# Move the forget-gate arithmetic and the decayed query/key products of the mixing phase from the Vector engine to GpSimd, with two new semaphores

A Trainium2 kernel in raw Bass, reviewed for correctness before it was run.

## The reference

~~~python
import jax, jax.numpy as jnp
from jax import lax
import numpy as np
D_MODEL = 1024
BATCH = 1
SEQ = 1024
DEPTH = 2
DEC_BATCH = 1
DEC_SEQ = 32
PAST_LEN = 1024
CHUNK = 64
N_META = 16
Q_BLOCK = 128
GROUP_W = D_MODEL // 4
D_MIX = 4 * GROUP_W
H_A = 4
DK_A = GROUP_W // H_A
DV_A = GROUP_W // H_A
H_B = 4
HD_B = GROUP_W // H_B
FOX_BIAS_MEAN = 2.0
H_C = 4
HD_C = GROUP_W // H_C
H_IDX = 8
D_IDX = 32
TOP_K_MAX = 256
IDX_SCALE = (H_IDX * D_IDX) ** -0.5
H_D = 4
HD_D = GROUP_W // H_D
ROPE_BASE = 10000.0
EPS = 1e-6
SPLIT_SIZES = (
    GROUP_W, GROUP_W, GROUP_W, GROUP_W,
    GROUP_W, GROUP_W, GROUP_W, H_B, GROUP_W,
    GROUP_W, HD_C, HD_C, GROUP_W, H_IDX * D_IDX, D_IDX, H_IDX,
    GROUP_W, GROUP_W, GROUP_W, GROUP_W,
)
N_IN = sum(SPLIT_SIZES)
kernel_name = 'hymba_hgrn2_fox_dsa_retnet_stream'
def _rms(x, g):
    xf = x.astype(jnp.float32)
    y = xf * lax.rsqrt(jnp.mean(xf * xf, axis=-1, keepdims=True) + EPS)
    return (y * g.astype(jnp.float32)).astype(x.dtype)
def _head_rms(o):
    of = o.astype(jnp.float32)
    return (of * lax.rsqrt(jnp.mean(of * of, axis=-1, keepdims=True) + EPS)).astype(o.dtype)
def _rope(x, pos):
    half = x.shape[-1] // 2
    inv = ROPE_BASE ** (-jnp.arange(half, dtype=jnp.float32) / half)
    ang = pos.astype(jnp.float32)[:, None] * inv[None, :]
    cos = jnp.cos(ang)[None, :, None, :]
    sin = jnp.sin(ang)[None, :, None, :]
    x1 = x[..., :half].astype(jnp.float32)
    x2 = x[..., half:].astype(jnp.float32)
    return jnp.concatenate([x1 * cos - x2 * sin, x1 * sin + x2 * cos], axis=-1).astype(x.dtype)
def _ret_log_gamma():
    return jnp.log(1.0 - 2.0 ** (-5.0 - jnp.arange(H_D, dtype=jnp.float32)))
def _project(xn, w_in, fox_b, lb, log_gamma, pos):
    B, T, _ = xn.shape
    dt = xn.dtype
    split_idx = [int(i) for i in np.cumsum(SPLIT_SIZES)[:-1]]
    (aq, af, ai, ag, bq, bk, bv, bf, bg, cq, ck, cv, cg, ciq, cik, ciw,
     dq, dk, dv, dg) = jnp.split(xn @ w_in, split_idx, axis=-1)
    heads = lambda t, h: t.reshape(B, T, h, -1)
    f_a = lb + (1.0 - lb) * jax.nn.sigmoid(af.astype(jnp.float32))
    mix_a = (heads(aq, H_A), heads((1.0 - f_a).astype(dt), H_A), heads(ai, H_A),
             heads(jnp.log(f_a), H_A))
    logf_b = jax.nn.log_sigmoid(bf.astype(jnp.float32) + fox_b.astype(jnp.float32))
    mix_b = (heads(bq, H_B), heads(bk, H_B), heads(bv, H_B), logf_b)
    mix_c = (heads(cq, H_C), ck, cv, heads(ciq, H_IDX), cik, ciw)
    q_d = _rope(heads(dq, H_D), pos)
    k_d = _rope(heads(dk, H_D), pos) * (HD_D ** -0.5)
    logf_d = jnp.broadcast_to(log_gamma[:, None], (B, T, H_D, HD_D))
    mix_d = (q_d, k_d, heads(dv, H_D), logf_d)
    return mix_a, mix_b, mix_c, mix_d, (ag, bg, cg, dg)
def _gla(q, k, v, logf, s0, block):
    B, T, H, DK = q.shape
    DV = v.shape[-1]
    n = T // block
    f32 = jnp.float32
    def blocks(a):
        return jnp.moveaxis(a.reshape((B, n, block) + a.shape[2:]), 1, 0)
    causal = jnp.tril(jnp.ones((block, block), bool))[None, :, :, None, None]
    def step(S, inp):
        qb, kb, vb, gb = (t.astype(f32) for t in inp)
        b = jnp.cumsum(gb, axis=1)
        inter = jnp.einsum('bthk,bhkv->bthv', qb * jnp.exp(b), S)
        decay = jnp.exp(jnp.where(causal, b[:, :, None] - b[:, None, :], -jnp.inf))
        att = jnp.einsum('bthk,bshk,btshk->bhts', qb, kb, decay)
        intra = jnp.einsum('bhts,bshv->bthv', att, vb)
        b_end = b[:, -1]
        S_new = jnp.exp(b_end)[..., None] * S + jnp.einsum(
            'bshk,bshv->bhkv', kb * jnp.exp(b_end[:, None] - b), vb)
        return S_new, inter + intra
    S, o = lax.scan(step, s0.astype(f32), (blocks(q), blocks(k), blocks(v), blocks(logf)))
    o = jnp.moveaxis(o, 0, 1).reshape(B, T, H, DV)
    return o.astype(v.dtype), S
def _gla_prompt(q, k, v, logf):
    B, _, H, DK = q.shape
    s0 = jnp.zeros((B, H, DK, v.shape[-1]), jnp.float32)
    m = N_META
    o_m, s_m = _gla(q[:, :m], k[:, :m], v[:, :m], logf[:, :m], s0, m)
    o_r, s_r = _gla(q[:, m:], k[:, m:], v[:, m:], logf[:, m:], s_m, CHUNK)
    return jnp.concatenate([o_m, o_r], axis=1), s_r
def _spans(length):
    return [(0, N_META)] + [(s, s + Q_BLOCK) for s in range(N_META, length, Q_BLOCK)]
def _fox_attend(q, k, v, c_q, c_k, pos_q, pos_k):
    s = jnp.einsum('bqhd,bkhd->bhqk', q, k).astype(jnp.float32) * (HD_B ** -0.5)
    s = s + (jnp.swapaxes(c_q, 1, 2)[..., :, None] - jnp.swapaxes(c_k, 1, 2)[..., None, :])
    s = jnp.where((pos_k[None, :] <= pos_q[:, None])[None, None], s, -jnp.inf)
    p = jax.nn.softmax(s, axis=-1).astype(v.dtype)
    return jnp.einsum('bhqk,bkhd->bqhd', p, v)
def _fox_prompt(q, k, v, logf):
    L = q.shape[1]
    c = jnp.cumsum(logf.astype(jnp.float32), axis=1)
    pos = jnp.arange(L)
    outs = [_fox_attend(q[:, s:e], k[:, :e], v[:, :e], c[:, s:e], c[:, :e], pos[s:e], pos[:e])
            for s, e in _spans(L)]
    return jnp.concatenate(outs, axis=1)
def _dsa_attend(q, k, v, iq, ik, iw, cid_q, cid_k, k_top):
    sc = jnp.einsum('bqhd,bkd->bqhk', iq, ik).astype(jnp.float32)
    score = jnp.einsum('bqhk,bqh->bqk', jax.nn.relu(sc), iw.astype(jnp.float32)) * IDX_SCALE
    adm = cid_k[None, :] <= cid_q[:, None]
    score = jnp.where(adm[None], score, -jnp.inf)
    kk = min(k_top, k.shape[1])
    _, sel = lax.top_k(score, kk)
    gather = jax.vmap(lambda a, i: a[i])
    k_sel = gather(k, sel)
    v_sel = gather(v, sel)
    valid = cid_k[sel] <= cid_q[None, :, None]
    s = jnp.einsum('bqhd,bqsd->bqhs', q, k_sel).astype(jnp.float32) * (HD_C ** -0.5)
    s = jnp.where(valid[:, :, None, :], s, -jnp.inf)
    p = jax.nn.softmax(s, axis=-1).astype(v.dtype)
    return jnp.einsum('bqhs,bqsd->bqhd', p, v_sel)
def _dsa_prompt(q, k, v, iq, ik, iw):
    L = q.shape[1]
    cid = jnp.concatenate([jnp.full((N_META,), -1, jnp.int32),
                           jnp.arange(L - N_META, dtype=jnp.int32) // CHUNK])
    k_top = min(TOP_K_MAX, (L - N_META) // 4)
    outs = [_dsa_attend(q[:, s:e], k[:, :e], v[:, :e], iq[:, s:e], ik[:, :e], iw[:, s:e],
                        cid[s:e], cid[:e], k_top)
            for s, e in _spans(L)]
    return jnp.concatenate(outs, axis=1)
def _merge(o_a, o_b, o_c, o_d, gates, w_out, g_post):
    B, T = o_a.shape[:2]
    flat = lambda o: o.reshape(B, T, GROUP_W)
    ag, bg, cg, dg = gates
    y = jnp.concatenate([flat(_head_rms(o_a)) * jax.nn.silu(ag),
                         flat(o_b) * jax.nn.silu(bg),
                         flat(o_c) * jax.nn.silu(cg),
                         flat(_head_rms(o_d)) * jax.nn.silu(dg)], axis=-1)
    return _rms(y @ w_out, g_post)
def setup_inputs(seed: int = 0) -> dict:
    key = jax.random.key(seed)
    ks = jax.random.split(key, 17)
    nrm = lambda k, s, scale=1.0: jax.random.normal(k, s, jnp.float32) * scale
    return {
        'x_prompt': nrm(ks[0], (BATCH, SEQ, D_MODEL)),
        'x_sample': nrm(ks[1], (DEC_BATCH, DEC_SEQ, D_MODEL)),
        'state_hgrn': nrm(ks[2], (DEPTH, DEC_BATCH, H_A, DK_A, DV_A), 0.5),
        'cache_fox_k': nrm(ks[3], (DEPTH, DEC_BATCH, PAST_LEN, H_B, HD_B)),
        'cache_fox_v': nrm(ks[4], (DEPTH, DEC_BATCH, PAST_LEN, H_B, HD_B)),
        'cache_fox_logf': jax.nn.log_sigmoid(FOX_BIAS_MEAN + nrm(ks[5], (DEPTH, DEC_BATCH, PAST_LEN, H_B))),
        'cache_dsa_k': nrm(ks[6], (DEPTH, DEC_BATCH, PAST_LEN, HD_C)),
        'cache_dsa_v': nrm(ks[7], (DEPTH, DEC_BATCH, PAST_LEN, HD_C)),
        'cache_dsa_idx_k': nrm(ks[8], (DEPTH, DEC_BATCH, PAST_LEN, D_IDX)),
        'state_ret': nrm(ks[9], (DEPTH, DEC_BATCH, H_D, HD_D, HD_D), 0.5),
        'meta_tokens': nrm(ks[10], (N_META, D_MODEL)),
        'w_in': nrm(ks[11], (DEPTH, D_MODEL, N_IN), D_MODEL ** -0.5),
        'w_out': nrm(ks[12], (DEPTH, D_MIX, D_MODEL), D_MIX ** -0.5),
        'fox_bias': FOX_BIAS_MEAN + nrm(ks[13], (DEPTH, H_B), 0.5),
        'hgrn_lb': nrm(ks[14], (DEPTH, H_A * DK_A), 0.5),
        'norm_pre': 1.0 + nrm(ks[15], (DEPTH, D_MODEL), 0.05),
        'norm_post': 1.0 + nrm(ks[16], (DEPTH, D_MODEL), 0.05),
    }
def reference(x_prompt, x_sample, state_hgrn, cache_fox_k, cache_fox_v, cache_fox_logf,
              cache_dsa_k, cache_dsa_v, cache_dsa_idx_k, state_ret, meta_tokens, w_in, w_out,
              fox_bias, hgrn_lb, norm_pre, norm_post):
    dt = x_prompt.dtype
    sm = jax.nn.softmax(hgrn_lb.astype(jnp.float32), axis=0)
    lbs = jnp.cumsum(sm, axis=0) - sm[0:1]
    log_gamma = _ret_log_gamma()
    B = x_prompt.shape[0]
    xp = jnp.concatenate([jnp.broadcast_to(meta_tokens.astype(dt)[None], (B, N_META, D_MODEL)),
                          x_prompt], axis=1)
    xs = x_sample
    Lp = xp.shape[1]
    T = xs.shape[1]
    past = cache_fox_k.shape[2]
    pos_p = jnp.arange(Lp) - N_META
    pos_s = past + jnp.arange(T)
    pos_all = jnp.arange(past + T)
    cid_all = pos_all // CHUNK
    k_top_s = min(TOP_K_MAX, (past + T) // 4)
    ph, pfk, pfv, pfl, pck, pcv, pci, pr = [], [], [], [], [], [], [], []
    sh, sfk, sfv, sfl, sck, scv, sci, sr = [], [], [], [], [], [], [], []
    for l in range(DEPTH):
        xn = _rms(xp, norm_pre[l])
        mix_a, mix_b, mix_c, mix_d, gates = _project(xn, w_in[l], fox_bias[l], lbs[l], log_gamma, pos_p)
        o_a, st_a = _gla_prompt(*mix_a)
        q_b, k_b, v_b, lf_b = mix_b
        o_b = _fox_prompt(q_b, k_b, v_b, lf_b)
        q_c, k_c, v_c, iq_c, ik_c, iw_c = mix_c
        o_c = _dsa_prompt(q_c, k_c, v_c, iq_c, ik_c, iw_c)
        o_d, st_d = _gla_prompt(*mix_d)
        xp = xp + _merge(o_a, o_b, o_c, o_d, gates, w_out[l], norm_post[l])
        ph.append(st_a); pfk.append(k_b); pfv.append(v_b); pfl.append(lf_b)
        pck.append(k_c); pcv.append(v_c); pci.append(ik_c); pr.append(st_d)
        xn = _rms(xs, norm_pre[l])
        mix_a, mix_b, mix_c, mix_d, gates = _project(xn, w_in[l], fox_bias[l], lbs[l], log_gamma, pos_s)
        o_a, st_a = _gla(*mix_a, state_hgrn[l], T)
        q_b, k_b, v_b, lf_b = mix_b
        kb_all = jnp.concatenate([cache_fox_k[l], k_b], axis=1)
        vb_all = jnp.concatenate([cache_fox_v[l], v_b], axis=1)
        c_all = jnp.cumsum(jnp.concatenate([cache_fox_logf[l].astype(jnp.float32), lf_b], axis=1), axis=1)
        o_b = _fox_attend(q_b, kb_all, vb_all, c_all[:, past:], c_all, pos_s, pos_all)
        q_c, k_c, v_c, iq_c, ik_c, iw_c = mix_c
        kc_all = jnp.concatenate([cache_dsa_k[l], k_c], axis=1)
        vc_all = jnp.concatenate([cache_dsa_v[l], v_c], axis=1)
        ic_all = jnp.concatenate([cache_dsa_idx_k[l], ik_c], axis=1)
        o_c = _dsa_attend(q_c, kc_all, vc_all, iq_c, ic_all, iw_c, cid_all[past:], cid_all, k_top_s)
        o_d, st_d = _gla(*mix_d, state_ret[l], T)
        xs = xs + _merge(o_a, o_b, o_c, o_d, gates, w_out[l], norm_post[l])
        sh.append(st_a); sfk.append(k_b); sfv.append(v_b); sfl.append(lf_b)
        sck.append(k_c); scv.append(v_c); sci.append(ik_c); sr.append(st_d)
    y_prompt = xp[:, N_META:]
    y_sample = xs
    st = lambda xs_list: jnp.stack(xs_list, axis=0).astype(dt)
    hgrn_p, fox_k_p, fox_v_p, fox_logf_p = st(ph), st(pfk), st(pfv), st(pfl)
    dsa_k_p, dsa_v_p, dsa_idx_k_p, ret_p = st(pck), st(pcv), st(pci), st(pr)
    hgrn_s, fox_k_s, fox_v_s, fox_logf_s = st(sh), st(sfk), st(sfv), st(sfl)
    dsa_k_s, dsa_v_s, dsa_idx_k_s, ret_s = st(sck), st(scv), st(sci), st(sr)
    return (y_prompt, y_sample,
            hgrn_p, fox_k_p, fox_v_p, fox_logf_p, dsa_k_p, dsa_v_p, dsa_idx_k_p, ret_p,
            hgrn_s, fox_k_s, fox_v_s, fox_logf_s, dsa_k_s, dsa_v_s, dsa_idx_k_s, ret_s)
_drawn_inputs = setup_inputs
def setup_inputs(seed=0):
    import zlib
    import numpy as np
    out = dict(_drawn_inputs(seed))
    spreads = {}
    factors = {}
    for name, (base, spread) in spreads.items():
        noise = np.random.default_rng([zlib.crc32(name.encode()), seed]).standard_normal(out[name].shape)
        drawn = base * np.exp(spread * noise) if base else spread * noise
        out[name] = __import__('jax').numpy.asarray(drawn.astype(out[name].dtype))
    for name, factor in factors.items():
        out[name] = (out[name] * factor).astype(out[name].dtype)
    return out
~~~

## The kernel before

This version passed the check below.

Parts that the change does not touch are left out, as marked.

~~~python
from contextlib import ExitStack
import numpy as np
import concourse.bass as bass
from concourse import mybir
F32, BF16, U8, I32 = mybir.dt.float32, mybir.dt.bfloat16, mybir.dt.uint8, mybir.dt.int32
ALU = mybir.AluOpType
ACT = mybir.ActivationFunctionType
X = mybir.AxisListType.X
P = 128
D, DEPTH, SEQ, NS, META, PAST = 1024, 2, 1024, 32, 16, 1024
H, HD = 4, 64
NI, DI = 8, 32
TOP = 256
EPS = 1e-6
BIG = 1e30
NT = 1 + SEQ // P
CH = D // P
HALF = 64
SMETA = HALF - META
NCACHE = PAST // P
N_IN = 4012
AQ, AF, AI, AG, BQ, BK, BV, BF, BG = 0, 256, 512, 768, 1024, 1280, 1536, 1792, 1796
CQ, CK, CV, CG, CIQ, CIK, CIW, DQ, DK, DV, DG = 2052, 2308, 2372, 2436, 2692, 2948, 2980, 2988, 3244, 3500, 3756
GROUPS = [(CIQ, DQ)] + [(c, min(c + 512, CIQ)) for c in range(BQ, CIQ, 512)] + [(c, c + 512) for c in (*range(0, BQ, 512), *range(DQ, N_IN, 512))]
NG = len(GROUPS)
NIX = DQ - CIQ
G_ATT = 1 + -(-(CIQ - BQ) // 512)
def width(t):
    return HALF + P * t
SW = PAST + NS
# ... lines 31 to 104 left out
def encoder(nc, ins, outs, cf_d, cb_d, cm_d, cf_at, cb_at, cm_at):
# ... lines 106 to 109 left out
    res_d = nc.dram_tensor("residual", (NT * P, D), F32, kind="Internal").ap()
    prj_d = nc.dram_tensor("projected", (NT * P, N_IN), F32, kind="Internal").ap()
# ... lines 112 to 114 left out
    with ctx:
        def sb(name, shape, dt=F32):
            return ctx.enter_context(nc.sbuf_tensor(name, shape, dt))
        all_sems = []
        def sem(name):
            s = ctx.enter_context(nc.semaphore(name))
            all_sems.append(s)
            return s
        NKA = 5
# ... lines 124 to 143 left out
        ARENA = 21900
# ... lines 145 to 160 left out
        WMAX = width(NT - 1)
        UNITS = ["s"] + list(range(2, NT))
# ... lines 163 to 186 left out
        KA = [cn([H, HD + 1]) for _ in range(NKA)]
        QA = [cn([H, HD + 1]) for _ in range(2)]
        QT = [cn([H, P]) for _ in range(4)]
# ... lines 190 to 197 left out
        ARENA_MIX = ARENA - 3584
        cx = carve(arena, ARENA_MIX)
        LA = [cx([3, 256]) for _ in range(2)]
        LD = [cx([3, 256]) for _ in range(2)]
        LG = [cx([4, 256]) for _ in range(2)]
        XR = [cx([D]) for _ in range(3)]
# ... lines 204 to 206 left out
        QKA = cx([2, 2 * P])
        QKD = cx([2, 2 * P])
        dl = [cx([2 * P]) for _ in range(2)]
        E = [cx([2 * P]) for _ in range(2)]
        split = cx([4, 4 * P // 2])
        QFA, QFD = cx([2, 2, P]), cx([2, 2, P])
        QL = [split[:, i, :].rearrange("p (g e n) -> p g e n", g=2, e=2) for i in range(2)]
        KL = [split[:, 2 + i, :] for i in range(2)]
        Y = cx([4, 256])
# ... lines 216 to 248 left out
        ps = ctx.enter_context(nc.psum_tensor("ps", [P, 8 * 512], F32))
# ... lines 250 to 253 left out
        IJ = [(u, h) for u in UNITS for h in range(NI)]
        tile_of = lambda u: 0 if u == "s" else u
        UNIT_GROUPS = [["s"]] + [[t + 4, t] for t in range(NT - 5)] + [[NT - 1]]
        AU = [(m, u) for m in ("fox", "dsa") for group in UNIT_GROUPS for u in group]
        AJ = [(m, u, h) for m in ("fox", "dsa") for group in UNIT_GROUPS for h in (range(H) if group != ["s"] else [0]) for u in group]
        group_of = {(m, u): (m, i) for m in ("fox", "dsa") for i, group in enumerate(UNIT_GROUPS) for u in group}
        DSA_TILES = {"s": NCACHE + 1, "p": NT}
        KS = {mu: [] for mu in AU}
# ... lines 262 to 265 left out
        KSL = [k for mu in AU for k in KS[mu]]
        FKS = [k for k in KSL if k[0] == "fox"]
# ... lines 268 to 282 left out
        IT = [("c", 0), ("c", 1), ("k", 0), ("k", 1), ("k", 2)] + [("q", u) for u in UNITS]
# ... lines 284 to 314 left out
        AT = []
# ... lines 316 to 338 left out
        PLAN = plan_attend()
        EARLY = AJ[-9:]
        job_no = {j: i for i, j in enumerate(AJ)}
        unit_no = {u: i for i, u in enumerate(AU)}
        for what, key in PLAN:
            if what == "prep":
                AT.append(key)
            elif what == "turn":
                AT.extend(("p",) + key + (g,) for g in range(len(pt_groups(key[:2]))))
        many = [a for a in AT[:AT.index(("p",) + AJ[0] + (0,))]]
# ... lines 349 to 359 left out
        before = {a: ([b for b in preps[:preps.index(a)] if tbank[b] == tbank[a]] or [None])[-1] for a in preps}
        attend_end = {e: sem(f"attend_end_{e}") for e in "ADP"}
        ld_mix = [sem(f"ld_mix{i}") for i in range(3)]
        ld_mix_slot, ld_mix_at = ring(T_all, len(ld_mix))
        ld_res = [sem(f"ld_res{i}") for i in range(3)]
        ld_res_slot, ld_res_at = ring(T_all, len(ld_res))
        LEV = [(t, j) for t in T_all for j in (["ret", 0] + list(range(1, 6 if t == 0 else 8)))]
        EXPS = [k for k in LEV if k[1] not in ("ret", 0)]
        def level_bank(k):
            return (3, 0, 1)[[j for t, j in LEV if t == k[0]].index(k[1]) % 3]
        st_init = sem("st_init")
        x_sig, x_sig_at = sem("x_sig"), steps(T_all)
        x_kf, x_kf_at = sem("x_kf"), steps(T_all)
        x_lf, x_lf_at = sem("x_lf"), steps(T_all)
        x_rope, x_rope_at = sem("x_rope"), steps(T_all)
        x_b, x_b_at = sem("x_b"), steps(T_all)
        x_qk, x_qk_at = sem("x_qk"), steps(T_all)
        x_qkd, x_qkd_at = sem("x_qkd"), steps(T_all)
        x_eb, x_eb_at = sem("x_eb"), steps(T_all)
        x_qke, x_qke_at = sem("x_qke"), steps(T_all)
        x_qf, x_qf_at = sem("x_qf"), steps(T_all)
        x_split = sem("x_split")
        x_qkde, x_qkde_at = sem("x_qkde"), steps(T_all)
        x_dl, x_dl_at = sem("x_dl"), steps(EXPS)
        x_E, x_E_at = sem("x_E"), steps(EXPS)
        x_ql, x_ql_at = sem("x_ql"), steps(EXPS)
        x_lv, x_lv_at = sem("x_lv"), steps(LEV)
        x_cp, x_cp_at = sem("x_cp"), steps(LEV)
        x_o, x_o_at = sem("x_o"), steps(T_all)
        x_su, x_su_at = sem("x_su"), steps(T_all)
        x_s, x_s_at = sem("x_s"), steps(T_all)
        x_oe, x_oe_at = sem("x_oe"), steps(T_all)
# ... lines 392 to 439 left out
        with nc.Fori(0, DEPTH) as layer:
            at_layer = bass.ds(layer, 1)
            with nc.Block() as block:
                @block.sync
                def _(sp):
# ... lines 445 to 485 left out
                    def mix_loads(t):
                        if t >= 3:
                            sp.wait_ge(x_su, x_su_at[t - 3])
                            sp.wait_ge(x_g, x_g_at[t - 3])
                        r = slice(t * P, (t + 1) * P)
# ... lines 491 to 495 left out
                    W_OUT_AT = [u for group in UNIT_GROUPS[2:4] for u in group]
# ... lines 497 to 589 left out
                def _(pe):
# ... lines 591 to 820 left out
                    OUT_CUT = [6, 8, 9, 10, 11, 12, 13, 14, 15, 16]
                    for t in T_all:
# ... lines 823 to 832 left out
                        for g in range(2):
                            o = tr(bank(1, 256 + P * g, P), kA[t % 2][:, g * P:(g + 1) * P], C("ident"))
                        o.then_inc(x_qk, 1)
                        pe.wait_ge(x_rope, x_rope_at[t])
                        if t >= 1:
# ... lines 838 to 845 left out
                        for pos, k in enumerate(levels):
                            j = k[1]
                            if j == "ret":
                                pe.wait_ge(x_qkde, 2 * x_qkde_at[t])
                                keys, queries, n_ = QKD[:, 1], QFD, P
                            elif j == 0:
                                pe.wait_ge(x_qf, 2 * x_qf_at[t])
                                pe.wait_ge(x_eb, x_eb_at[t])
                                keys, queries, n_ = QKA[:, 1], QFA, P
                            else:
                                pe.wait_ge(x_ql, 3 * x_ql_at[k])
                                keys, queries, n_ = KL[j % 2], QL[j % 2], P // 2
                            if pos >= 3:
                                pe.wait_ge(x_cp, x_cp_at[levels[pos - 3]])
                            for g in range(2):
                                o = mm(bank(level_bank(k), 2 * n_ * g, 2 * n_), keys[:, g * P:(g + 1) * P],
                                       queries[:, g].rearrange("p e n -> p (e n)"), start=True, stop=True)
                            o.then_inc(x_lv, 1)
                            if t >= 2 and pos < len(OUT_CUT) - 2:
                                project_out(t - 2, OUT_CUT[1 + pos], OUT_CUT[2 + pos])
                            if t >= 1 and pos == 6:
                                turn_y(t - 1)
                        if t == 0:
                            pe.wait_ge(st_init, 64)
                        pe.wait_ge(x_cp, x_cp_at[levels[-1]])
                        if t >= 1:
                            pe.wait_ge(x_yA, x_yA_at[t - 1])
                            pe.wait_ge(x_yD, x_yD_at[t - 1])
                        for m, att, vv, qb, st in ((0, attA, la[:, 2, :], QbA, s_hgrn), (1, attD, ld[:, 2, :], QbD, s_ret)):
                            for h in range(H):
                                a, b = hp(h)
                                oc = (6 + h % 2) * 512 + P * m + HD * (h // 2)
                                o = mm(ps[:, oc:oc + HD], att[:, h, :], vv[:, HD * h:HD * h + HD], start=True, stop=False, skip_group_check=True)
                                n_ = NS if t == 0 else P
                                o = mm(ps[0:n_, oc:oc + HD], qb[a:b, (h // 2) * P:(h // 2) * P + n_], st[a:b, 0 if t == 0 else 1, h // 2, :],
                                       start=False, stop=True, skip_group_check=True)
                        o.then_inc(x_o, 1)
                        for m, ke, vv in ((0, kendA, la[:, 2, :]), (1, kendD[t % 2], ld[:, 2, :])):
                            for h in range(H):
                                a, b = hp(h)
                                for s, (r0, r1) in ([(0, (0, 32)), (1, (32, 64))] if t == 0 else [(1, (0, P))]):
                                    oc = (2 + 1 - s) * 512 + P * m + HD * (h // 2)
                                    o = mm(ps[a:b, oc:oc + HD], ke[r0:r1, HD * h:HD * h + HD], vv[r0:r1, HD * h:HD * h + HD], start=True, stop=True, skip_group_check=True)
                        o.then_inc(x_su, 1)
                        if t >= 1:
                            project_out(t - 1, 0, OUT_CUT[0])
# ... lines 892 to 929 left out
                def _(act):
                    own = [0]
                    A = nc.scalar.activation
# ... lines 933 to 963 left out
                    act.wait_ge(lb_diff, 1)
                    A(lb[:, :], lb[:, :], ACT.Exp).then_inc(lb_exp, 1)
                    act.wait_ge(p_ev, p_ev_at[(0, NT - 1)])
                    act.dma_start(dsa_idx_k_p[at_layer, 0, 0:META].rearrange("o t d -> (o t) d"), idxtok[SMETA:HALF, 0, 256:256 + DI]).then_inc(st_misc, 16)
# ... lines 968 to 1038 left out
                    def start_forget(t):
                        act.wait_ge(ld_mix[ld_mix_slot[t]], ld_mix_at[t] * 6)
                        A(sig[t % 2], LA[t % 3][:, 1, :], ACT.Exp, scale=-1.0).then_inc(act_own, one_more(own))
                        act.wait_ge(act_own, own[0])
                        A(sig[t % 2], sig[t % 2], ACT.Identity, bias=C("one")).then_inc(x_sig, 1)
                    def start_gates(t):
                        if t >= 2:
# ... lines 1046 to 1050 left out
                    def log_forget(t):
                        act.wait_ge(x_kf, x_kf_at[t])
                        if t >= 2:
                            act.wait_ge(x_b, x_b_at[t - 2])
                        A(lfA[t % 2], sig[t % 2], ACT.Ln).then_inc(x_lf, 1)
                    def norm_out(t):
                        act.wait_ge(x_out, x_out_at[t])
# ... lines 1058 to 1105 left out
                    for t in T_all:
                        act.wait_ge(x_b, x_b_at[t])
                        if t >= 1:
                            act.wait_ge(x_s, x_s_at[t - 1])
                            act.wait_ge(x_su, x_su_at[t - 1])
                        nc.scalar.copy(bT, bank(0, 0, 256)).then_inc(act_own, one_more(own))
                        A(expb, bank(0, 0, 256), ACT.Exp).then_inc(act_own, one_more(own))
                        A(kex, bank(0, 256, 256), ACT.Exp).then_inc(x_eb, 1)
                        act.wait_ge(x_qkd, x_qkd_at[t])
                        nc.scalar.copy(QKD[:, 0, :], bank(2, 0, 256)).then_inc(act_own, one_more(own))
                        nc.scalar.mul(QKD[:, 1, :], bank(2, 256, 256), HD ** -0.5).then_inc(act_own, one_more(own))
                        if t == 0:
                            act.wait_ge(x_split, 1)
                        act.wait_ge(act_own, own[0])
                        for e in range(2):
                            r = slice(HD * e, HD * e + HD)
                            nc.scalar.copy(QFD[r, :, e, :], bank(2, 0, 256)[r].rearrange("p (g n) -> p g n", g=2)).then_inc(x_qkde, 1)
                        act.wait_ge(x_qke, x_qke_at[t])
                        for e in range(2):
                            r = slice(HD * e, HD * e + HD)
                            nc.scalar.copy(QFA[r, :, e, :], QKA[r, 0].rearrange("p (g n) -> p g n", g=2)).then_inc(x_qf, 1)
                        exps = [k for k in EXPS if k[0] == t]
                        for i in range(8):
# ... lines 1129 to 1163 left out
                def _(dve):
                    own = [0]
                    V = nc.vector
# ... lines 1167 to 1174 left out
                    for t in T_all:
# ... lines 1176 to 1178 left out
                        V.tensor_copy(xnT[:, 4:8, t * P:(t + 1) * P], bank(2 * (t % 2) + 1).rearrange("p (c n) -> p c n", c=4)).then_inc(n_evD, 1)
                    V.tensor_tensor(lb[:, :], lb_raw[:, 0, :], lb_raw[:, 1, :], ALU.subtract).then_inc(lb_diff, 1)
                    dve.wait_ge(lb_exp, 1)
                    V.tensor_scalar(lb[:, :], lb[:, :], 1.0, None, ALU.add).then_inc(dve_own, one_more(own))
                    dve.wait_ge(dve_own, own[0])
                    V.reciprocal(lb[:, :], lb[:, :]).then_inc(dve_own, one_more(own))
                    dve.wait_ge(dve_own, own[0])
                    V.tensor_scalar(lb[:, :], lb[:, :], lbsel[:, 0:1], None, ALU.mult).then_inc(dve_own, one_more(own))
                    dve.wait_ge(dve_own, own[0])
                    V.tensor_scalar(oml[:, :], lb[:, :], -1.0, 1.0, ALU.mult, ALU.add).then_inc(dve_own, one_more(own))
                    dve.wait_ge(dve_own, own[0])
                    dve.wait_ge(p_ev, p_ev_at[(0, NT - 1)])
# ... lines 1191 to 1213 left out
                    def count(op, thr, into):
                        for i, u in enumerate(UNITS):
                            r = rows_of(u)
                            th_ = thr if isinstance(thr, float) else thr[r, i:i + 1]
                            V.tensor_scalar(cmp_out[r, (i % 2) * WMAX:(i % 2) * WMAX + uw[u]], score[u][r], th_, 0.0, op, ALU.add, accum_out=into[r, i:i + 1]).then_inc(dve_own, one_more(own))
                            if i % 2:
                                dve.wait_ge(dve_own, own[0])
# ... lines 1221 to 1223 left out
                    dve.wait_ge(dve_own, own[0])
                    V.tensor_scalar(sg8, neg8, -2.0, 1.0, ALU.mult, ALU.add).then_inc(dve_own, one_more(own))
                    V.tensor_tensor(kp8, neg8, C("flipk"), ALU.mult).then_inc(dve_own, one_more(own))
                    dve.wait_ge(dve_own, own[0])
                    V.tensor_scalar(kp8, kp8, float(TOP), None, ALU.add).then_inc(dve_own, one_more(own))
                    for i, u in enumerate(UNITS):
                        V.tensor_scalar(score[u][rows_of(u)], score[u][rows_of(u)], sg8[rows_of(u), i:i + 1], None, ALU.mult).then_inc(dve_own, one_more(own))
# ... lines 1231 to 1246 left out
                    for i, u in enumerate(UNITS):
                        r, w = rows_of(u), uw[u]
                        keep, equal = cmp_out[r, 0:w], cmp_out[r, WMAX:WMAX + w]
                        rank = relu[1][r, 0:w]
                        V.tensor_scalar(keep, score[u][r], thr8[r, i:i + 1], 0.0, ALU.is_gt, ALU.add, accum_out=gcnt8[r, i:i + 1]).then_inc(dve_own, one_more(own))
                        V.tensor_scalar(equal, score[u][r], thr8[r, i:i + 1], None, ALU.is_equal).then_inc(dve_own, one_more(own))
                        dve.wait_ge(dve_own, own[0])
                        V.tensor_scalar(gcnt8[r, i:i + 1], gcnt8[r, i:i + 1], -1.0, float(TOP), ALU.mult, ALU.add).then_inc(dve_own, one_more(own))
                        V.tensor_tensor_scan(rank, CB("oneb")[r].broadcast_to([r.stop, w]), equal, 0.0, ALU.mult, ALU.add).then_inc(dve_own, one_more(own))
                        dve.wait_ge(dve_own, own[0])
                        V.scalar_tensor_tensor(out=equal, in0=rank, scalar=gcnt8[r, i:i + 1], in1=equal, op0=ALU.is_le, op1=ALU.mult).then_inc(dve_own, one_more(own))
                        dve.wait_ge(dve_own, own[0])
                        V.tensor_tensor(keep, keep, equal, ALU.add).then_inc(dve_own, one_more(own))
                        dve.wait_ge(dve_own, own[0])
                        o = V.tensor_scalar(pen[u][r], keep, 0.0, -BIG, ALU.is_equal, ALU.mult)
# ... lines 1262 to 1265 left out
                    def finish(m, u, h):
                        n = job_no[(m, u, h)]
                        dve.wait_ge(a_pv, a_pv_at[(m, u, h)])
                        o0, c0 = 7 * 512, 0 if m == "fox" else 256
                        V.reciprocal(rinv[:, n % 4:n % 4 + 1], rsum[:, n % 4:n % 4 + 1]).then_inc(dve_own, one_more(own))
                        dve.wait_ge(dve_own, own[0])
                        if u == "s":
# ... lines 1273 to 1275 left out
                                    dve.wait_ge(dve_own, own[0])
                                src = ps[r, o0 + (HD * h if m == "fox" else 0):o0 + (HD * h if m == "fox" else 0) + HD]
                                o = V.tensor_scalar(o_bc[0:NS, 0, c0 + HD * h:c0 + HD * h + HD], src, rinv[r, n % 4:n % 4 + 1], None, ALU.mult)
                                if h < H - 1:
                                    o.then_inc(dve_own, one_more(own))
                            o.then_inc(a_o, 1)
                        else:
                            r = slice(32, HALF) if u == 0 else slice(0, P)
                            o = V.tensor_scalar(o_bc[r, u, c0 + HD * h:c0 + HD * h + HD], ps[r, o0:o0 + HD], rinv[r, n % 4:n % 4 + 1], None, ALU.mult)
                            o.then_inc(a_o, 1)
                    def sigmoid(t):
                        dve.wait_ge(x_sig, x_sig_at[t])
                        V.reciprocal(sig[t % 2], sig[t % 2]).then_inc(dve_own, one_more(own))
                    def forget(t):
                        f = sig[t % 2]
                        dve.wait_ge(dve_own, own[0])
                        V.tensor_tensor(f, f, oml[:, :], ALU.mult).then_inc(dve_own, one_more(own))
                        dve.wait_ge(dve_own, own[0])
                        V.tensor_tensor(f, f, lb[:, :], ALU.add).then_inc(dve_own, one_more(own))
                        dve.wait_ge(dve_own, own[0])
                        if t >= 2:
                            dve.wait_ge(x_qk, x_qk_at[t - 2])
                        V.tensor_scalar(kA[t % 2], f, -1.0, 1.0, ALU.mult, ALU.add).then_inc(x_kf, 1)
                    dve.wait_ge(pad_keys, 1)
                    for what, key in PLAN:
                        if what == "prep" and evac_of[key] == "D":
                            dve.wait_ge(a_tr, a_tr_at[key])
                            copy_keys(V.tensor_copy, key, dve_own, own).then_inc(a_teD, 1)
                        elif what == "score":
                            m, u, h = key
                            n = job_no[key]
                            dve.wait_ge(a_sc, a_sc_at[key])
                            lo, hi = span((m, u))
                            s, base = n % 4, 1536 * (n % 2)
                            V.tensor_reduce(mneg[:, s:s + 1], ps[:, base + lo:base + hi], X, ALU.max, negate=True).then_inc(a_max, 1)
                        elif what == "turn":
                            for g in range(len(pt_groups(key[:2]))):
                                a = ("p",) + key + (g,)
                                if evac_of[a] == "D":
                                    dve.wait_ge(a_tr, a_tr_at[a])
                                    copy_p(V.tensor_copy, a, a_teD, dve_own, own)
                            if key == EARLY[1]:
                                sigmoid(0)
                            elif key == EARLY[2]:
                                forget(0)
                        elif what == "pv":
                            finish(*key)
                    dve.wait_ge(a_o, a_o_at[AJ[-1]])
                    dve.wait_ge(dve_own, own[0])
                    V.memset(ors, 1.0).then_inc(attend_end["D"], 1)
                    dve.wait_ge(attend_end["A"], 1)
                    dve.wait_ge(attend_end["D"], 1)
                    dve.wait_ge(attend_end["P"], 1)
                    def gates(t, i):
                        if i == 0:
                            dve.wait_ge(x_eg, x_eg_at[t])
                        o = V.reciprocal(eg[t % 2][:, i], eg[t % 2][:, i])
                        if i < 3:
                            o.then_inc(dve_own, one_more(own))
# ... lines 1335 to 1348 left out
                    def head_squares(t):
                        dve.wait_ge(x_oe, x_oe_at[t])
                        V.tensor_reduce(hs, sqAD, X, ALU.add).then_inc(x_hs, 1)
                    def turned_y(t):
                        dve.wait_ge(x_yt, x_yt_at[t])
# ... lines 1354 to 1357 left out
                    for t in T_all:
                        v = "0" if t == 0 else "1"
                        if t >= 1:
                            head_squares(t - 1)
                        dve.wait_ge(x_qk, x_qk_at[t])
                        V.tensor_copy(QKA.rearrange("p a b -> p (a b)"), bank(1)).then_inc(x_qke, 1)
                        levels = [k for k in LEV if k[0] == t]
                        exps = levels[2:]
                        def decays(k):
                            size = 1 << k[1]
                            bv = bT.rearrange("p (b s) -> p b s", s=size)
                            V.tensor_tensor(dl[k[1] % 2].rearrange("p (b s) -> p b s", s=size), bv,
                                            bv[:, :, size // 2 - 1:size // 2].broadcast_to([P, 2 * P // size, size]), ALU.subtract).then_inc(x_dl, 1)
                        dve.wait_ge(x_eb, x_eb_at[t])
                        decays(exps[0])
                        decays(exps[1])
                        dve.wait_ge(x_qke, x_qke_at[t])
                        V.tensor_tensor(QbA, QKA[:, 0], expb, ALU.mult).then_inc(dve_own, one_more(own))
                        V.tensor_tensor(kendA, kA[t % 2], kex, ALU.mult).then_inc(dve_own, one_more(own))
                        dve.wait_ge(x_qkde, 2 * x_qkde_at[t])
                        V.tensor_tensor(QbD, QKD[:, 0], C("gq" + v), ALU.mult).then_inc(dve_own, one_more(own))
                        dve.wait_ge(x_zero, x_zero_at[t])
                        dve.wait_ge(dve_own, own[0])
                        def take(k):
                            dve.wait_ge(x_lv, x_lv_at[k])
                            if k != levels[0]:
                                dve.wait_ge(x_cp, x_cp_at[LEV[LEV.index(k) - 1]])
                            b = level_bank(k)
                            if k[1] == "ret":
                                o = V.tensor_tensor(attD.rearrange("p h n -> p (h n)"), bank(b), C("dec" + v), ALU.mult)
                            elif k[1] == 0:
                                a = cm_at["level0"][0]
                                o = V.copy_predicated(attA, cm[:, None, a:a + P].broadcast_to([P, H, P]), bank(b).rearrange("p (h n) -> p h n", h=H))
# ... lines 1391 to 1397 left out
                        for i in range(8):
                            if i < len(exps):
# ... lines 1400 to 1405 left out
                                first = slice(0, size // 2)
                                V.tensor_tensor(cut_(KL[k[1] % 2])[:, :, :, first], cut_(QKA[:, 1])[:, :, :, first], cut_(E[k[1] % 2])[:, :, :, first], ALU.mult).then_inc(x_ql, 1)
                                for e in range(2):
                                    r = slice(HD * e, HD * e + HD)
                                    V.tensor_tensor(QL[k[1] % 2][r, :, e, :].rearrange("p g (b i) -> p g b i", i=size // 2),
                                                    cut_(QKA[:, 0])[r, :, :, size // 2:], cut_(E[k[1] % 2])[r, :, :, size // 2:], ALU.mult).then_inc(x_ql, 1)
                                if i + 2 < len(exps):
                                    decays(exps[i + 2])
                                take(levels[i + 1])
                            elif i == len(exps):
                                take(levels[-1])
                            if i == 2 and t + 1 < NT:
                                sigmoid(t + 1)
                            if i == 3 and t + 1 < NT:
                                forget(t + 1)
                            if i == 6 and t >= 1:
                                turned_y(t - 1)
                        if t == 0:
                            for i in range(4):
                                gates(0, i)
                        if t + 1 < NT:
                            gates(t + 1, 0)
                        if t >= 2:
                            residual(t - 2)
                        if t + 1 < NT:
                            gates(t + 1, 1)
                        dve.wait_ge(x_su, x_su_at[t])
                        if t == 0:
                            dve.wait_ge(st_init, 64)
                            for m, s in ((0, s_hgrn), (1, s_ret)):
                                for g in range(2):
                                    dec = expb[:, P * g + 31:P * g + 32] if m == 0 else C("gs0")[:, g:g + 1]
                                    V.scalar_tensor_tensor(out=s[:, 0, g, :], in0=s[:, 0, g, :], scalar=dec, in1=bank(3, P * m + HD * g, HD), op0=ALU.mult, op1=ALU.add).then_inc(dve_own, one_more(own))
                                if m == 1:
                                    dve.wait_ge(dve_own, own[0])
# ... lines 1441 to 1444 left out
                        else:
                            for m, s in ((0, s_hgrn), (1, s_ret)):
                                for g in range(2):
                                    dec = expb[:, P * g + P - 1:P * g + P] if m == 0 else C("gs1")[:, g:g + 1]
                                    if (m, g) == (1, 1):
                                        dve.wait_ge(dve_own, own[0])
# ... lines 1451 to 1464 left out
                def _(pool):
# ... lines 1466 to 1486 left out
                    pool.wait_ge(ld_fox, 32)
                    nc.gpsimd.tensor_tensor(lf_all, blog, foxb[:, None, :].broadcast_to([P, NT, H]), ALU.add).then_inc(pool_own, one_more(own))
                    pool.wait_ge(pool_own, own[0])
                    nc.gpsimd.tensor_scalar(lf_t2, lf_all, 0.0, None, ALU.min).then_inc(lf_min, 1)
                    nc.gpsimd.memset(run_c[:, 0], 0.0).then_inc(pool_own, one_more(own))
                    for i in range(NCACHE):
                        pool.wait_ge(pool_own, own[0])
                        nc.gpsimd.tensor_tensor(run_c[:, i + 1], run_c[:, i], lfc[:, i], ALU.add).then_inc(pool_own, one_more(own))
                    pool.wait_ge(lf_ln, 1)
                    nc.gpsimd.tensor_tensor(lf_all, lf_t2, lf_t1, ALU.subtract).then_inc(lf_ready, 1)
                    pool.wait_ge(lf_ready, 1)
                    nc.gpsimd.tensor_scalar(run_p[:, 1], lf_all[:, 0], C("sum0")[:, 0:1], None, ALU.mult).then_inc(pool_own, one_more(own))
                    for t in range(1, NT - 1):
                        pool.wait_ge(pool_own, own[0])
                        nc.gpsimd.tensor_tensor(run_p[:, t + 1], run_p[:, t], lf_all[:, t], ALU.add).then_inc(pool_own, one_more(own))
                    pool.wait_ge(pool_own, own[0])
                    nc.gpsimd.memset(small[:, 85:86], 0.0).then_inc(lf_run, 1)
# ... lines 1504 to 1511 left out
                    G = nc.gpsimd
                    half = HD // 2
                    def rotate(t):
# ... lines 1515 to 1517 left out
                        qk = LD[t % 3][:, 0:2, :].rearrange("p a (h d) -> p (a h) d", d=half)
                        rp = rope[t % 2]
                        G.tensor_tensor(rc.rearrange("p a b c -> p (a b) c"), qk, cosv, ALU.mult).then_inc(pool_own, one_more(own))
                        G.tensor_tensor(rs_.rearrange("p a b c -> p (a b) c"), qk, sinv, ALU.mult).then_inc(pool_own, one_more(own))
                        pool.wait_ge(pool_own, own[0])
                        if t >= 2:
                            pool.wait_ge(x_su, x_su_at[t - 2])
                        G.tensor_tensor(rp[:, :, 0], rc[:, :, 0], rs_[:, :, 1], ALU.subtract).then_inc(pool_own, one_more(own))
                        G.tensor_tensor(rp[:, :, 1], rs_[:, :, 0], rc[:, :, 1], ALU.add).then_inc(pool_own, one_more(own))
                        pool.wait_ge(pool_own, own[0])
                        G.tensor_tensor(kendD[t % 2].rearrange("p (h d) -> p h d", h=H), rp[:, H:].rearrange("p h a d -> p h (a d)"),
                                        C("gk0" if t == 0 else "gk1")[:, :, None].broadcast_to([P, H, HD]), ALU.mult).then_inc(x_rope, 1)
                    pool.wait_ge(a_pv, a_pv_at[("fox", NT - 1, H - 1)])
                    rotate(0)
                    pool.wait_ge(attend_end["A"], 1)
                    pool.wait_ge(attend_end["D"], 1)
                    pool.wait_ge(attend_end["P"], 1)
                    def silu(t):
                        pool.wait_ge(x_er, x_er_at[t])
                        G.tensor_tensor(eg[t % 2], eg[t % 2], LG[t % 3], ALU.mult).then_inc(x_g, 1)
                    def gated(t):
                        pool.wait_ge(x_hr, x_hr_at[t])
                        pool.wait_ge(x_g, x_g_at[t])
                        G.tensor_tensor(oAD, oAD, hr[:, :, None].broadcast_to([P, 2 * H, HD]), ALU.mult).then_inc(pool_own, one_more(own))
                        if t >= 1:
                            pool.wait_ge(x_yt, x_yt_at[t - 1])
                        e = eg[t % 2]
                        G.tensor_tensor(Y[:, 1:3], o_bc[:, t, :].rearrange("p (a b) -> p a b", a=2), e[:, 1:3], ALU.mult).then_inc(pool_own, one_more(own))
                        oad = oAD.rearrange("p (m h) d -> p m (h d)", m=2)
                        pool.wait_ge(pool_own, own[0])
# ... lines 1548 to 1554 left out
                    def add_residual(t):
                        pool.wait_ge(x_zr, x_zr_at[t])
                        pool.wait_ge(ld_res[ld_res_slot[t]], ld_res_at[t])
                        G.tensor_tensor(z[t % 2], z[t % 2], XR[t % 3], ALU.add).then_inc(x_z, 1)
                    G.memset(split, 0.0).then_inc(pool_own, one_more(own))
                    G.memset(QFA, 0.0).then_inc(pool_own, one_more(own))
                    G.memset(QFD, 0.0).then_inc(pool_own, one_more(own))
                    pool.wait_ge(pool_own, own[0])
                    G.memset(small[:, 88:89], 0.0).then_inc(x_split, 1)
                    clear(0)
                    for t in T_all:
                        if t >= 1:
                            clear(t)
                            gated(t - 1)
                        if t + 1 < NT:
                            rotate(t + 1)
                        if t == 0:
                            silu(0)
                        if t >= 2:
                            add_residual(t - 2)
                        if t + 1 < NT:
                            silu(t + 1)
                    gated(NT - 1)
                    add_residual(NT - 2)
                    add_residual(NT - 1)
            nc.all_engine_barrier(sems_to_clear=range(ids[0], ids[-1] + 1))
_INS = ["x_prompt", "x_sample", "state_hgrn", "cache_fox_k", "cache_fox_v", "cache_fox_logf", "cache_dsa_k", "cache_dsa_v",
        "cache_dsa_idx_k", "state_ret", "meta_tokens", "w_in", "w_out", "fox_bias", "hgrn_lb", "norm_pre", "norm_post"]
_LP = META + SEQ
_OUTS = [(1, SEQ, D), (1, NS, D), (DEPTH, 1, H, HD, HD), (DEPTH, 1, _LP, H, HD), (DEPTH, 1, _LP, H, HD), (DEPTH, 1, _LP, H),
# ... lines 1585 to 1587 left out
def kernel(**inputs):
# ... lines 1589 to 1592 left out
    for name in _INS:
        arrays[f"in_{name}"] = np.ascontiguousarray(inputs[name])
        args.append(nc.dram_tensor(f"in_{name}", arrays[f"in_{name}"].shape, F32, kind="ExternalInput").ap())
    res = [nc.dram_tensor(f"out_{i}", shape, F32, kind="ExternalOutput").ap() for i, shape in enumerate(_OUTS)]
    consts, where = [], []
    for name, (array, at) in zip(("const_a", "const_b", "const_c"), constants()):
        arrays[name] = array
        consts.append(nc.dram_tensor(name, array.shape, F32, kind="ExternalInput").ap())
# ... lines 1601 to 1605 left out
~~~

## The change

The mixing phase loads the Vector engine heavily, so part of its elementwise work moves to GpSimd. Vector keeps the reciprocal of the sigmoid and signals it on `x_sg`. GpSimd then forms `f` and `kA` in `forget`, and `QbA`, `kendA` and `QbD` in a new `decayed`. TensorE waits on `x_qb` before it uses the decayed operands.

~~~diff
--- before.py
+++ after.py
@@ -368,9 +368,11 @@
         def level_bank(k):
             return (3, 0, 1)[[j for t, j in LEV if t == k[0]].index(k[1]) % 3]
         st_init = sem("st_init")
         x_sig, x_sig_at = sem("x_sig"), steps(T_all)
+        x_sg, x_sg_at = sem("x_sg"), steps(T_all)
         x_kf, x_kf_at = sem("x_kf"), steps(T_all)
+        x_qb, x_qb_at = sem("x_qb"), steps(T_all)
         x_lf, x_lf_at = sem("x_lf"), steps(T_all)
         x_rope, x_rope_at = sem("x_rope"), steps(T_all)
         x_b, x_b_at = sem("x_b"), steps(T_all)
         x_qk, x_qk_at = sem("x_qk"), steps(T_all)
@@ -867,8 +869,9 @@
                                 turn_y(t - 1)
                         if t == 0:
                             pe.wait_ge(st_init, 64)
                         pe.wait_ge(x_cp, x_cp_at[levels[-1]])
+                        pe.wait_ge(x_qb, x_qb_at[t])
                         if t >= 1:
                             pe.wait_ge(x_yA, x_yA_at[t - 1])
                             pe.wait_ge(x_yD, x_yD_at[t - 1])
                         for m, att, vv, qb, st in ((0, attA, la[:, 2, :], QbA, s_hgrn), (1, attD, ld[:, 2, :], QbD, s_ret)):
@@ -1284,19 +1287,9 @@
                             o = V.tensor_scalar(o_bc[r, u, c0 + HD * h:c0 + HD * h + HD], ps[r, o0:o0 + HD], rinv[r, n % 4:n % 4 + 1], None, ALU.mult)
                             o.then_inc(a_o, 1)
                     def sigmoid(t):
                         dve.wait_ge(x_sig, x_sig_at[t])
-                        V.reciprocal(sig[t % 2], sig[t % 2]).then_inc(dve_own, one_more(own))
-                    def forget(t):
-                        f = sig[t % 2]
-                        dve.wait_ge(dve_own, own[0])
-                        V.tensor_tensor(f, f, oml[:, :], ALU.mult).then_inc(dve_own, one_more(own))
-                        dve.wait_ge(dve_own, own[0])
-                        V.tensor_tensor(f, f, lb[:, :], ALU.add).then_inc(dve_own, one_more(own))
-                        dve.wait_ge(dve_own, own[0])
-                        if t >= 2:
-                            dve.wait_ge(x_qk, x_qk_at[t - 2])
-                        V.tensor_scalar(kA[t % 2], f, -1.0, 1.0, ALU.mult, ALU.add).then_inc(x_kf, 1)
+                        V.reciprocal(sig[t % 2], sig[t % 2]).then_inc(x_sg, 1)
                     dve.wait_ge(pad_keys, 1)
                     for what, key in PLAN:
                         if what == "prep" and evac_of[key] == "D":
                             dve.wait_ge(a_tr, a_tr_at[key])
@@ -1315,10 +1308,8 @@
                                     dve.wait_ge(a_tr, a_tr_at[a])
                                     copy_p(V.tensor_copy, a, a_teD, dve_own, own)
                             if key == EARLY[1]:
                                 sigmoid(0)
-                            elif key == EARLY[2]:
-                                forget(0)
                         elif what == "pv":
                             finish(*key)
                     dve.wait_ge(a_o, a_o_at[AJ[-1]])
                     dve.wait_ge(dve_own, own[0])
@@ -1371,12 +1362,8 @@
                         dve.wait_ge(x_eb, x_eb_at[t])
                         decays(exps[0])
                         decays(exps[1])
                         dve.wait_ge(x_qke, x_qke_at[t])
-                        V.tensor_tensor(QbA, QKA[:, 0], expb, ALU.mult).then_inc(dve_own, one_more(own))
-                        V.tensor_tensor(kendA, kA[t % 2], kex, ALU.mult).then_inc(dve_own, one_more(own))
-                        dve.wait_ge(x_qkde, 2 * x_qkde_at[t])
-                        V.tensor_tensor(QbD, QKD[:, 0], C("gq" + v), ALU.mult).then_inc(dve_own, one_more(own))
                         dve.wait_ge(x_zero, x_zero_at[t])
                         dve.wait_ge(dve_own, own[0])
                         def take(k):
                             dve.wait_ge(x_lv, x_lv_at[k])
@@ -1415,10 +1402,8 @@
                             elif i == len(exps):
                                 take(levels[-1])
                             if i == 2 and t + 1 < NT:
                                 sigmoid(t + 1)
-                            if i == 3 and t + 1 < NT:
-                                forget(t + 1)
                             if i == 6 and t >= 1:
                                 turned_y(t - 1)
                         if t == 0:
                             for i in range(4):
@@ -1526,13 +1511,35 @@
                         G.tensor_tensor(rp[:, :, 1], rs_[:, :, 0], rc[:, :, 1], ALU.add).then_inc(pool_own, one_more(own))
                         pool.wait_ge(pool_own, own[0])
                         G.tensor_tensor(kendD[t % 2].rearrange("p (h d) -> p h d", h=H), rp[:, H:].rearrange("p h a d -> p h (a d)"),
                                         C("gk0" if t == 0 else "gk1")[:, :, None].broadcast_to([P, H, HD]), ALU.mult).then_inc(x_rope, 1)
+                    def forget(t):
+                        f = sig[t % 2]
+                        pool.wait_ge(x_sg, x_sg_at[t])
+                        G.tensor_tensor(f, f, oml[:, :], ALU.mult).then_inc(pool_own, one_more(own))
+                        pool.wait_ge(pool_own, own[0])
+                        G.tensor_tensor(f, f, lb[:, :], ALU.add).then_inc(pool_own, one_more(own))
+                        pool.wait_ge(pool_own, own[0])
+                        if t >= 2:
+                            pool.wait_ge(x_qk, x_qk_at[t - 2])
+                        G.tensor_scalar(kA[t % 2], f, -1.0, 1.0, ALU.mult, ALU.add).then_inc(x_kf, 1)
                     pool.wait_ge(a_pv, a_pv_at[("fox", NT - 1, H - 1)])
                     rotate(0)
+                    forget(0)
                     pool.wait_ge(attend_end["A"], 1)
                     pool.wait_ge(attend_end["D"], 1)
                     pool.wait_ge(attend_end["P"], 1)
+                    def decayed(t):
+                        if t >= 1:
+                            pool.wait_ge(x_su, x_su_at[t - 1])
+                        pool.wait_ge(x_eb, x_eb_at[t])
+                        pool.wait_ge(x_qke, x_qke_at[t])
+                        pool.wait_ge(x_kf, x_kf_at[t])
+                        G.tensor_tensor(QbA, QKA[:, 0], expb, ALU.mult).then_inc(pool_own, one_more(own))
+                        G.tensor_tensor(kendA, kA[t % 2], kex, ALU.mult).then_inc(pool_own, one_more(own))
+                        pool.wait_ge(x_qkde, 2 * x_qkde_at[t])
+                        pool.wait_ge(pool_own, own[0])
+                        G.tensor_tensor(QbD, QKD[:, 0], C("gq0" if t == 0 else "gq1"), ALU.mult).then_inc(x_qb, 1)
                     def silu(t):
                         pool.wait_ge(x_er, x_er_at[t])
                         G.tensor_tensor(eg[t % 2], eg[t % 2], LG[t % 3], ALU.mult).then_inc(x_g, 1)
                     def gated(t):
@@ -1565,9 +1572,11 @@
                     for t in T_all:
                         if t >= 1:
                             clear(t)
                             gated(t - 1)
+                        decayed(t)
                         if t + 1 < NT:
+                            forget(t + 1)
                             rotate(t + 1)
                         if t == 0:
                             silu(0)
                         if t >= 2:
~~~

## The check

The check is the build for the chip, then a run in the instruction-level simulator with its race detector on. The run must end, and the outputs must be finite and agree with the reference within bounds. The ways it can end:

A. it passes
B. a data race: two accesses to the same memory (SBUF, PSUM or DRAM) that nothing orders, a PSUM bank conflict among them
C. a semaphore race: a wait that different increments can meet, or an increment or clear that is not ordered with a wait and can change what the wait sees
D. deadlock or hang: instructions wait on each other for ever, whether the build finds the cycle, the simulator stops, or the run times out
E. NaN or inf turns up in an output or on the way
F. wrong values: finite, but they differ from the reference by more than the check allows
G. a read of memory that was never written or still holds another tile's data, or an access out of bounds
H. the build refuses the kernel: no space, an operand or instruction that the hardware rules do not allow, or a check of the builder such as low-precision accumulation
I. the chip stops the program with an error

## The review, before the run

**Deadlock, the largest risk.** GpSimd now runs trip t as `clear(t)`, `gated(t-1)`, `decayed(t)`, `forget(t+1)`, `rotate(t+1)`, then `silu` and `add_residual`.
- `decayed(t)` needs `x_su[t-1]`, `x_eb[t]`, `x_qke[t]`, `x_kf[t]` and `x_qkde[t]`. All of these are produced before TensorE reaches its new `x_qb` wait, and none depends on it.
- `forget(t+1)` needs `x_sg[t+1]`, which Vector issues at `i == 2` of tile t. That point needs level results and `x_zero[t]`, and GpSimd gives `x_zero[t]` in `clear(t)`, earlier in its order.
- TensorE may stop in `turn_y(t - 1)` at `pos == 6` until `gated(t-1)` finishes. `gated(t-1)` stands before `decayed(t)`, so no cycle forms there.
- One edge cannot be closed from the visible text. ScalarE's `log_forget(t+1)` waits on `x_kf[t+1]`, which now stands behind `gated(t-1)` and so behind `x_hr[t-1]`. If ScalarE produces `x_hr[t-1]` after `log_forget(t+1)` in the same tile, it hangs. Vector runs `head_squares(t - 1)` first in tile t, and `turn_y` needs its outcome by position 6. An early place for the root on ScalarE is therefore much more likely. This order deserves the least trust.

**Start-up.** `forget(0)` stands before the three `attend_end` waits, so an early `log_forget(0)` on ScalarE cannot lock against them. It waits for `x_sg[0]` (Vector, at `EARLY[1]`) and follows the wait on the last fox `a_pv`. Its write to `kA[0]` comes one attention job earlier than before at most. The arena declaration of `kA` is not shown. The `EARLY` writes already needed that space to be free during DSA attention.

**`sig`.** ScalarE Exp → `x_sig` → Vector reciprocal → `x_sg` → GpSimd → `x_kf` → ScalarE Ln. Reuse two tiles later starts on ScalarE, which has already waited for `x_kf` of the old tile. `oml` and `lb` were finished under `dve_own` waits long before `x_sg`.

**`kA[t % 2]`.** The overwrite in `forget(t)` waits for `x_qk[t-2]`, which covers TensorE's transposes. The other reader, `kendA`, is on GpSimd itself and is closed by the `pool_own` wait in `decayed`.

**`QbA`, `kendA`, `QbD`.** They are rewritten only after `pool.wait_ge(x_su, x_su_at[t - 1])`, which follows TensorE's last read of all three. `x_qb` sits on the third product, after `pool.wait_ge(pool_own, own[0])`, so it covers the first two. The Trainium skill's GPSIMD Engine Reference warns that consecutive GpSimd instructions are no barrier between its cores. The explicit waits in `forget` and `decayed` respect that.

**`expb`, `kex`, `QKD`.** ScalarE rewrites them after `act.wait_ge(x_su, x_su_at[t - 1])`. `x_su` now follows TensorE's `x_qb` wait, so GpSimd's reads are finished.

**`QKA`.** Vector rewrites it in tile t+1, after `dve.wait_ge(x_su, x_su_at[t])` at the end of tile t. The same chain covers it.

**Waits removed from Vector.** Dropping `x_qkde` exposes no PSUM reader: TensorE still waits for it before the "ret" level. The `dve_own` waits inside the old `forget` were absent in the last tile, so later Vector code cannot have depended on them there. The wait before `take` stays.

**Counts.** With NT = 9, `x_sg`, `x_kf` and `x_qb` each rise nine times per layer, from one engine and in tile order. Their waits run from 1 to 9. `x_qkde` rises by two per tile and is waited for at `2 * x_qkde_at[t]`. The closing barrier clears the whole range, and both new semaphores come from `sem()`. Two more should fit.

**Engine rules and numerics.** All moved operands are SBUF buffers, so the rule that GpSimd has no PSUM access (Trainium skill, PSUM page) is kept. Shapes match, two-operand and scalar forms are already used on this engine, and the formulas are unchanged. No buffer loses its initial write.

Chances: A 81%, B 5%, C 2%, D 7%, E 1%, F 1%, G 1%, H 2%, I 0%.

Forecast: A

## The result

The version passed the check.

## Which parts matter

Each of these was run through the same check:

- the change without its part at lines 871 to 1298 (from `if t >= 1:`) of the kernel before: deadlocked ("DeadlockException: Deadlock detected! / simulate(): machine quiescent with 33 timeline(s) still parked — deadlock: /   core 0 I-3327: parked on DeviceAcquire { device: Engine { engine: PE, component: WAIT_STAGE }, role: OTHER, parts: DeviceParts { mask: 65535, mode: 0 } }")
- the change without its part at lines 1535 to 1570 (from `def silu(t):`) of the kernel before: deadlocked ("DeadlockException: Deadlock detected! / simulate(): machine quiescent with 45 timeline(s) still parked — deadlock: /   core 0 I-3524: parked on DeviceAcquire { device: Engine { engine: PE, component: WAIT_STAGE }, role: OTHER, parts: DeviceParts { mask: 65535, mode: 0 } }")

## Why

The version passed the build and the simulator run with the race detector on. Each of the two runs with a part left out lacks the increments of one new signal, and neither ended. The rest is read from the code.

**`x_sg`, Vector to GpSimd.** By the hunk headers, the part at lines 871 to 1298 holds TensorE's `x_qb` wait, the new increment in `sigmoid` and the removal of Vector's `forget`. Without it, `sigmoid(0)`, which Vector issues at `EARLY[1]`, raises `dve_own` and nothing raises `x_sg`. On GpSimd, `forget(0)` stands after `rotate(0)` and before the three `attend_end` waits. Its `pool.wait_ge(x_sg, x_sg_at[t])` can then never be met. `x_kf` stays at zero and ScalarE's `log_forget` cannot go on. The run deadlocked. The PE instruction in the message is not tied here to a line.

**`x_qb`, GpSimd to TensorE.** The part at lines 1535 to 1570 holds `decayed`, its call and the call `forget(t + 1)`. On TensorE, `pe.wait_ge(x_qb, x_qb_at[t])` stands after the level products and before the matmuls with `QbA` and `QbD`. The only increment is on the last product in `decayed`, so without it TensorE cannot leave trip 0. `x_kf` also stops at one, so `log_forget(1)` cannot proceed either. That run deadlocked too; which wait parked first is not settled.

**No cycle in the full version.** In a middle trip GpSimd runs `clear(t)`, `gated(t - 1)`, `decayed(t)`, then `forget(t + 1)`. What `decayed(t)` waits for is produced without TensorE passing its new wait of trip t: `x_eb`, `x_qke` and `x_qkde` come from work ahead of it, `x_kf` from `forget(t)` earlier on GpSimd, and `x_su[t-1]` from the trip before. `forget(t + 1)` needs `sigmoid(t + 1)`, which Vector issues at `i == 2`, after levels that do not use `QbA`, `kendA` or `QbD`. The pass closes the remaining question about ScalarE's order.

**All three products behind one signal.** `QbA` and `kendA` raise `pool_own`, and `pool.wait_ge(pool_own, own[0])` stands before the `QbD` product that raises `x_qb`. One count of `x_qb` therefore vouches for three writes. Without TensorE's wait alone, no other wait shown before those matmuls in trip 0 vouches for all three of GpSimd's writes; `x_cp` is the signal of the level results (not run).

**Reuse of buffers.** `pool.wait_ge(x_su, x_su_at[t - 1])` holds back the rewrite of `QbA`, `kendA` and `QbD` until TensorE has read the old ones. In the other direction, ScalarE rewrites `expb`, `kex` and `QKD`, and Vector rewrites `QKA`, only after `x_su` of the old tile. `x_su` follows TensorE's `x_qb` wait, so GpSimd's reads are over. Had `x_qb` been waited for after `x_su` was raised, that chain would be gone (not run).

**`kA` and `sig`.** `pool.wait_ge(x_qk, x_qk_at[t - 2])` covers TensorE's transposes, and the `pool_own` wait in `decayed` covers the `kendA` product. ScalarE's `Ln` waits for `x_kf`, the last step of `forget`. `oml` and `lb` are covered through `x_sg`, since Vector waited for its own writes to them before the first `sigmoid`.

**Counts.** `x_sg`, `x_kf` and `x_qb` each rise once per tile from one engine, nine times per layer, and the closing barrier clears them.

Neither run removed a single wait, so the evidence does not show that each wait by itself is needed.

## On a chip

A simulator pass leaves open whether the move saves time. The Trainium skill's GPSIMD Engine Reference puts two-input elementwise work at about half of Vector's speed there, and says the engine contends with Vector instructions that have two SBUF inputs; nothing shown measures this kernel on a chip.

## The review in hindsight

The forecast was right. The deciding step was to follow GpSimd's new program order against TensorE's and Vector's: what `decayed(t)` waits for is "produced before TensorE reaches its new `x_qb` wait, and none depends on it". Tracing `x_su` past the new wait then closed the reuse of `expb`, `kex`, `QKD` and `QKA` in one chain. The two deadlocks with a part left out agree with the weight given to those signals.

There is one real gap. The review says the waits in the old `forget` "were absent in the last tile, so later Vector code cannot have depended on them there". That reaches only code that runs in the last tile. `gates(t + 1, 0)` and `gates(t + 1, 1)` also run only when `t + 1 < NT`, so the argument says nothing about them. The pass closes the point.

## What to carry to other kernels

When work moves to another engine, list each signal the old place gave or implied, and find its new producer and its new waiter. A wait whose only increment went missing ends in a deadlock, as both runs with a part left out did. Then walk the new engine's whole trip in code order against the engines that wait for it. Where one increment vouches for several GpSimd writes, check that a compute instruction at or behind the last of them raises it, or that a wait on the earlier ones or an explicit drain stands before the instruction that raises it.
